# A change to a kernel

A Trainium2 kernel in raw Bass. Each change is traced through the code before it is run; then its result is given, and at the end why.

## The inputs

From the reference program:

~~~python
D_MODEL = 1024
BATCH = 1
SEQ = 512
DEPTH = 1
HEAD_DIM = 64
FOX_HEADS = 8
SB_HEADS = 4
POOL_GROUPS = 4
POOL_WINDOWS = (2, 4, 8, 16)
POOL_GROUP_DIM = 64
FOX_W = FOX_HEADS * HEAD_DIM
SB_W = SB_HEADS * HEAD_DIM
POOL_W = POOL_GROUPS * POOL_GROUP_DIM
D_MIX = FOX_W + POOL_W + SB_W
Q_BLOCK = 128
EPS = 1e-6
NEG = -1e30
IN_SPLITS = (
    FOX_W, FOX_W, FOX_W, FOX_W,
    FOX_HEADS,
    POOL_W, POOL_W,
    SB_W, SB_W, SB_W, SB_W,
)
D_IN = sum(IN_SPLITS)
DEPTH_2 = 2
N_A_LAYERS = DEPTH_2 // 2
N_B_LAYERS = DEPTH_2 - N_A_LAYERS
M_HEADS = 4
M_DV = D_MODEL // M_HEADS
M_DK = M_DV // 2
M_CHUNK = 64
GATE_CAP = 15.0
M_QK_W = M_HEADS * M_DK
M_V_W = M_HEADS * M_DV
M_IN_COLS = 2 * M_QK_W + 2 * M_V_W + 2 * M_HEADS
M_SPLITS = [M_QK_W, 2 * M_QK_W, 2 * M_QK_W + M_V_W, 2 * M_QK_W + 2 * M_V_W, 2 * M_QK_W + 2 * M_V_W + M_HEADS]
A_HEAD_DIM = 64
A_Q_HEADS = D_MODEL // A_HEAD_DIM
A_KV_HEADS = 4
A_GROUP = A_Q_HEADS // A_KV_HEADS
WINDOW = 128
PLE_DIM = 256
def setup_inputs(seed=0):
    out = dict(first_inputs(seed))
    for name, value in second_inputs(seed + 1).items():
        if name != "x":
            out[name + "_2"] = value
    return out
def setup_inputs(seed=0):
    import zlib
    import numpy as np
    out = dict(_drawn_inputs(seed))
    spreads = {}
    factors = {'norm_g': 4.388,
     'q_norm_g': 31.036,
     'k_norm_g': 26.308,
     'pool_scale': 22.882,
     'a_b_igate_2': 200.0,
     'a_head_norm_g_2': 200.0,
     'kv_b_2': 8.0,
     'b_b_q_2': 47.857,
     'b_sinks_2': 8.0,
     'b_b_o_2': 4.247,
     'ple_b_gate_2': 8.0,
     'a_b_fgate_2': 8.0}
    for name, (base, spread) in spreads.items():
        noise = np.random.default_rng([zlib.crc32(name.encode()), seed]).standard_normal(out[name].shape)
        drawn = base * np.exp(spread * noise) if base else spread * noise
        out[name] = __import__('jax').numpy.asarray(drawn.astype(out[name].dtype))
    for name, factor in factors.items():
        out[name] = (out[name] * factor).astype(out[name].dtype)
    return out
~~~

## The kernel

This version passes the check below. Parts that the changes do not touch are left out, as marked.

~~~python
from contextlib import ExitStack
import numpy as np
import concourse.bass as bass
from concourse import mybir
F32 = mybir.dt.float32
F32R = mybir.dt.float32r
I32 = mybir.dt.int32
BF16 = mybir.dt.bfloat16
ACT = mybir.ActivationFunctionType
ALU = mybir.AluOpType
P = 128
T = 512
NT = T // P
D = 1024
KD = D // P
D_FF = 4 * D
HALF_FF = D_FF // 2 // P
HD = 64
FOX_HEADS, SB_HEADS, POOL_GROUPS = 8, 4, 4
M_HEADS, M_DK, M_DV = 4, 128, 256
Q_HEADS = 16
POOL_WINDOWS = (2, 4, 8, 16)
PAD = POOL_WINDOWS[-1]
ROPE_DIM, ROPE_THETA = 16, 500000.0
ROPE_APART = 32
ALPHA = float((2 * 2) ** 0.25)
EPS, LN_EPS, CAP = 1e-6, 1e-5, 15.0
QK_SCALE = HD ** -0.5
NEG = -1e30
RAW_SLOTS, W_SLOTS = 2, 4
X_PARTS = 4
# ... lines 32 to 45 stand in the diff
PHASES += [(n.format(0), t, b, e) for n, t, b, e in _MLP]
PHASES += [("rope3", 10, 1, "act"), ("v3", 2, 1, "dve"), ("out3", 8, 1, "dve")]
PHASES += [(n.format(1), t, b, e) for n, t, b, e in _MLP]
class Phase:
    def __init__(self, first, tiles, per_tile, act_before, dve_before, reader):
        self.first, self.tiles, self.per_tile, self.reader = first, tiles, per_tile, reader
        self.blocks = int(tiles * per_tile)
        self.last = first + self.blocks
        self.act_before, self.dve_before = act_before, dve_before
        self.before = act_before if reader == "act" else dve_before
        self.bank_read = {}
def plan():
    out, block, act, dve, held = {}, 0, 0, 0, {}
    for name, tiles, per_tile, reader in PHASES:
        ph = out[name] = Phase(block, tiles, per_tile, act, dve, reader)
        ph.bank_read = dict(held)
# ... lines 62 to 68 left out
PLAN, N_BLOCKS = plan()
def constant_columns():
# ... lines 71 to 81 left out
    count = np.minimum(np.arange(PAD)[None, None, :] + 1.0, window[:, :, None])
# ... lines 83 to 95 left out
    at, cols = {}, []
    for name, a in parts.items():
        a = np.asarray(a, np.float32)
        at[name] = (sum(x.shape[1] for x in cols), a.shape[1])
# ... lines 100 to 128 left out
def build(nc, x, weights, constants, params, positions, ple_in, out):
    with ExitStack() as ctx:
        def sb(name, shape, dt=F32, where=None):
            if where is None:
                return ctx.enter_context(nc.sbuf_tensor(name, shape, dt, side="right"))
            return where.enter_context(nc.sbuf_tensor(name, shape, dt, side="left"))
        def sem(name):
            return ctx.enter_context(nc.semaphore(name))
        X = sb("X", [P, KD, T])
        A_hi = sb("A_hi", [P, KD, T], F32R, ctx)
        A_lo = sb("A_lo", [P, KD, T], F32R, ctx)
        W_raw = sb("W_raw", [P, RAW_SLOTS, KD * P])
        W_hi = sb("W_hi", [P, W_SLOTS, KD * P], F32R, ctx)
        W_lo = sb("W_lo", [P, W_SLOTS, KD * P], F32R, ctx)
        CONST = sb("CONST", [P, CONSTANTS.shape[1]])
        PARAM = sb("PARAM", [P, N_PARAMS])
        SUM, SQSUM = sb("SUM", [P, T]), sb("SQSUM", [P, T])
        SQ = sb("SQ", [P, 2, T])
# ... lines 147 to 149 left out
        SMALL = sb("SMALL", [P, 64])
# ... lines 151 to 153 left out
        HOLD, HOLD_ACT = sb("HOLD", [1, 1 + W_SLOTS]), sb("HOLD_ACT", [1, 20])
# ... lines 155 to 157 left out
        HEAD_MEAN_R = sb("HEAD_MEAN_R", [P, P], F32R)
        with ExitStack() as part:
# ... lines 160 to 176 stand in the diff
                SHARE, TO_TURN = sb("SHARE", [P, T], F32, sub), sb("TO_TURN", [P, T], F32, sub)
                MINUS_R = sb("MINUS_R", [P, 2, P], F32R, sub)
            with ExitStack() as sub:
                ATT = sb("ATT", [P, 2, PACKED], F32, sub)
            with ExitStack() as sub:
                SP_lo = sb("SP_lo", [P, 2, PACKED], F32R, sub)
# ... lines 183 to 186 left out
        with ExitStack() as part:
# ... lines 188 to 193 left out
            DEC = sb("DEC", [P, M_HEADS, PACKED], F32, part)
# ... lines 195 to 220 left out
        PS = ctx.enter_context(nc.psum_tensor("PS", [P, 8, T], F32))
        def const(name, width=None, row=slice(None), skip=0):
            at, full = CONST_AT[name]
            return CONST[row, at + skip:at + skip + (width or full)]
        def param(name, i=0, rows=slice(None)):
            at = PARAM_AT[name][0]
            return PARAM[rows, at + i:at + i + 1]
# ... lines 228 to 232 left out
        w_hi, w_lo = sem("w_hi"), sem("w_lo")
        raw_hi, raw_lo = sem("raw_hi"), sem("raw_lo")
        block_done = sem("block_done")
        sums_read = {"act": sem("sums_read_act"), "dve": sem("sums_read_dve")}
        by_act, by_dve = sums_read["act"], sums_read["dve"]
        a_hi, a_lo = sem("a_hi"), sem("a_lo")
# ... lines 239 to 242 left out
        var_ready, sd_ready = sem("var_ready"), sem("sd_ready")
        rstd_cols, rstd_ready = sem("rstd_cols"), sem("rstd_ready")
# ... lines 245 to 254 stand in the diff
        mix_ready = sem("mix_ready")
        gated = sem("gated")
# ... lines 257 to 259 left out
        qk_sq, qk_lo, qk_ms, qk_sd, qk_normed = (sem("qk_" + n) for n in ("sq", "lo", "ms", "sd", "normed"))
# ... lines 261 to 266 left out
        m_tanh, m_capped, m_soft, m_log_f, m_shifted, m_rows, m_cols_turned, m_cols = (
            sem("m_" + n) for n in ("tanh", "capped", "soft", "log_f", "shifted", "rows", "cols_turned", "cols"))
        m_spread, m_dec, m_scored, m_w, m_weighed, m_var, m_sd, m_normed, m_turned = (
            sem("m_" + n) for n in ("spread", "dec", "scored", "w", "weighed", "var", "sd", "normed", "turned"))
# ... lines 271 to 301 left out
        O_BANK, SPREAD_BANK = 1, 0
# ... lines 303 to 328 left out
        def packed(buffer, slot, j=None, skip=0, width=None):
# ... lines 330 to 365 left out
        A_STAGE = {n: i for i, n in enumerate(["norm", "mixed1", "x1", "mixed2", "ln0", "ln1", "ple0", "mixed3",
                                               "ln2", "ln3"])}
# ... lines 368 to 415 left out
        def _(pe):
            def product(phase, hi, lo, ready, ready_at, beside=None, woven=False,
# ... lines 418 to 471 left out
                def tile(i, j):
# ... lines 473 to 486 left out
                    for b in range(per):
                        slot = (ph.first + j * per + b) % W_SLOTS
                        pe.wait_ge(w_lo, i * per + (ph.first + b + 1))
                        for count, k in enumerate(order):
# ... lines 491 to 495 left out
                            first, last = at == 0, at == per * KD - 1
                            pe.matmul(PS[:, bank, :], W_hi[:, slot, w], hi[:, kk, :], start=first, stop=False)
                            pe.matmul(PS[:, bank, :], W_lo[:, slot, w], hi[:, kk, :], start=False, stop=False)
                            done = pe.matmul(PS[:, bank, :], W_hi[:, slot, w], lo[:, kk, :], start=False, stop=last)
# ... lines 500 to 507 left out
            def value_product(phase, finished):
                ph, banks = PLAN[phase], VALUE_BANKS[phase]
                def multiply(b, t, k):
                    slot, tokens = (ph.first + b) % W_SLOTS, slice(t * P, t * P + P)
                    w = slice(k % 2 * T, k % 2 * T + T)
                    if k == 0 and banks[t] in ph.bank_read:
                        reader, count = ph.bank_read[banks[t]]
                        pe.wait_ge(sums_read[reader], count)
                    out = PS[:, banks[t], :]
                    pe.matmul(out, A_hi[:, k, tokens], W_hi[:, slot, w], start=k == 0, stop=False)
                    pe.matmul(out, A_hi[:, k, tokens], W_lo[:, slot, w], start=False, stop=False)
                    return pe.matmul(out, A_lo[:, k, tokens], W_hi[:, slot, w], start=False, stop=k == KD - 1)
                for b in range(ph.tiles - 1):
                    pe.wait_ge(w_lo, ph.first + b + 1)
                    for k in (2 * b, 2 * b + 1):
                        for t in range(NT):
                            done = multiply(b, t, k)
                    done.then_inc(block_done, 1)
                b = ph.tiles - 1
                pe.wait_ge(w_lo, ph.first + b + 1)
                for t in range(NT):
# ... lines 529 to 534 stand in the diff
                    slot, tokens = (ph.first + b) % W_SLOTS, slice(t * P, t * P + P)
                    w = slice(k % 4 * 2 * P, (k % 4 + 1) * 2 * P)
                    out = PS[:, banks[t // 2], t % 2 * 2 * P:(t % 2 + 1) * 2 * P]
                    first, last = k == 0 and t % 2 == 0, k == KD - 1
                    pe.matmul(out, B_hi[:, k, tokens], W_hi[:, slot, w], start=first, stop=False, skip_group_check=True)
                    pe.matmul(out, B_hi[:, k, tokens], W_lo[:, slot, w], start=False, stop=False, skip_group_check=True)
                    return pe.matmul(out, B_lo[:, k, tokens], W_hi[:, slot, w], start=False, stop=last,
                                     skip_group_check=True)
                pe.wait_ge(w_lo, ph.first + 1)
                for t in range(NT):
                    for k in range(4):
                        done = multiply(0, t, k)
                done.then_inc(block_done, 1)
                between()
                pe.wait_ge(w_lo, ph.first + 2)
                for t in range(NT):
                    for k in range(4, KD):
                        done = multiply(1, t, k)
# ... lines 553 to 626 left out
            def head_norm(i):
                if i == 0:
                    pe.wait_ge(head_mean_in, 1)
                pe.wait_ge(qk_lo, i + 1)
                if i >= 2:
                    pe.wait_ge(qk_normed, i - 1)
                bank = PS[:, beside_bank(i), :]
                pe.matmul(bank, HEAD_MEAN_R[:], SQ_hi[:, i % 2, :], start=True, stop=False)
                pe.matmul(bank, HEAD_MEAN_R[:], SQ_lo[:, i % 2, :], start=False, stop=True).then_inc(qk_ms, 1)
# ... lines 636 to 774 left out
            def late_tile(i, bank, tiles=range(KD)):
                ph = PLAN["late1"]
                slot = (ph.first + i) % W_SLOTS
                pe.wait_ge(w_lo, ph.first + i + 1)
                for k in tiles:
                    w = slice(k * P, k * P + P)
                    pe.matmul(PS[:, bank, :], W_hi[:, slot, w], A_hi[:, k, :], start=k == 0, stop=False)
                    pe.matmul(PS[:, bank, :], W_lo[:, slot, w], A_hi[:, k, :], start=False, stop=False)
# ... lines 783 to 793 stand in the diff
                        pe.wait_ge(mix_ready, KD + FOX_HEADS // 2)
                    for j in range(NT):
                        if c == 0 and j == 2:
                            pe.wait_ge(by_act, late + 2)
# ... lines 798 to 806 left out
                def sums(h):
                    def add(part, j):
                        moving = packed(part, h % 2, j)
                        mm = pe.matmul(packed_scores(h, j), MINUS_R[:, 0, :], moving, start=False, stop=True,
                                       skip_group_check=True)
                        for i in range(j):
                            mm = pe.matmul(packed_scores(h, i, (j - i) * P), MINUS_R[:, 1, :], moving, start=False,
                                           stop=True, skip_group_check=True)
                        return mm
                    pe.wait_ge(sb_sp_hi, h + 1)
                    for j in (1, 2, 3, 0):
                        add(SP_hi, j)
                    pe.wait_ge(sb_sp_lo, h + 1)
                    for j in (1, 2):
                        add(SP_lo, j)
                    add(SP_lo, 3).then_inc(sb_summed, 1)
                    add(SP_lo, 0).then_inc(sb_summed, 1)
                def weigh(c):
                    pe.wait_ge(sb_att_later, 2 * c + 2)
                    for j in (1, 2, 3, 0):
                        if j == 0:
                            pe.wait_ge(sb_att, 2 * c + 2)
                        for h in (2 * c, 2 * c + 1):
                            half = slice(h % 2 * HD, h % 2 * HD + HD)
                            mm = pe.matmul(PS[half, 6 + c, j * P:T], V1[:, j, 4 + c, half], packed(ATT, h % 2, j),
# ... lines 832 to 844 stand in the diff
                pe.wait_ge(by_act, late + 4)
                pool_product(0)
# ... lines 847 to 854 left out
                pe.wait_ge(by_act, late + 6)
# ... lines 856 to 936 left out
            def from_a(phase, stage, beside=None, woven=False, between=None, by_halves=False, apart=False, order=range(KD)):
                product(phase, A_hi, A_lo, a_lo, KD * A_STAGE[stage], beside=beside, woven=woven,
                        between=between, by_halves=by_halves, apart=apart, order=order)
            def from_embedded(phase, beside=None, woven=False):
                product(phase, B_hi, B_lo, a_lo, KD * A_STAGE["ple0"], beside=beside, woven=woven)
            def project(l, half, i, k):
                ph = PLAN[f"proj{l}" + half]
                slot, bank = ph.first % W_SLOTS, PROJECTION_BANKS[i]
                if k == 0:
                    if i == 0:
                        pe.wait_ge(p_lo, l + 1)
                        pe.wait_ge(w_lo, ph.first + 1)
                    if bank in ph.bank_read:
                        reader, count = ph.bank_read[bank]
                        pe.wait_ge(sums_read[reader], count)
# ... lines 952 to 955 left out
                if k == 1:
                    mm.then_inc(block_done if i == ph.tiles - 1 else proj_part, 1)
            def mlp(l):
                for half, letter in enumerate("ab"):
                    from_a(f"up{l}{letter}", f"ln{2 * l}", woven=half == 0)
                    product(f"down{l}{letter}", H_hi, H_lo, h_lo, HALF_FF * (2 * l + half))
                layer_stats(2 * l + 1)
# ... lines 963 to 969 stand in the diff
            pe.wait_ge(qk_normed, 8)
            pe.wait_ge(by_act, PLAN["v1"].before)
            forgetting_attention()
            stick_breaking()
            from_a("out1", "mixed1", order=OUT1_ORDER)
# ... lines 975 to 1001 left out
        def _(act):
            own = Own(act, act_own)
            held, tables = [0], [8]
            def sums(phase, step):
                ph = PLAN[phase]
                def tile(i, j):
                    act.wait_ge(block_done, (i + 1) * int(ph.per_tile) + ph.first)
                    step(i, PS[:, j % ACC, :], ph.before + i)
                grouped(act, ph.tiles, tile, ACC)
# ... lines 1011 to 1030 left out
            def first_norm():
# ... lines 1032 to 1034 left out
                for k in range(KD):
                    if k % (KD // X_PARTS) == 0:
                        act.wait_ge(x_in[k // (KD // X_PARTS)], 16)
                    act.activation(R_hi[:, k, :], X[:, k, :], ACT.Identity, scale=param("norm_g", k)).then_inc(raw_hi, 1)
                act.dma_start(CONST[:, FIRST_CONSTANTS:], constants[:, FIRST_CONSTANTS:]).then_inc(c_rest, 16)
                for k in range(KD):
                    if k >= 3:
                        act.wait_ge(sq_added, k - 2)
                    act.activation(SQ[:, k % 2, :] if k else PS[:, 7, :], X[:, k, :], ACT.Square).then_inc(sq_ready, 1)
                act.wait_ge(p_in, 16)
                act.wait_ge(stats_done, 1)
# ... lines 1046 to 1055 stand in the diff
                if i >= 2:
                    act.wait_ge(qk_normed, i - 1)
                act.activation(MIX[:, i % 2, :], PS[:, 4 + i % 2, :], ACT.Sqrt, bias=EPS_COL[:, 0:1]).then_inc(qk_sd, 1)
            def head_squares(i):
                act.wait_ge(by_dve, i + 1)
                if i >= 2:
# ... lines 1062 to 1074 stand in the diff
                    for n in (i + 2, i + 3):
                        if n < 8:
# ... lines 1077 to 1089 stand in the diff
                    if t < NT - 1:
                        act.wait_ge(finished, t + 1)
                    else:
                        act.wait_ge(block_done, ph.last)
                    groups = dst(t).shape[1]
                    act.activation(dst(t), PS[:, VALUE_BANKS[phase][t], :].rearrange("p (g c) -> p g c", g=groups),
                                   ACT.Copy).then_inc(by_act, 1)
            def into(dst, func, bias=None):
                def step(i, bank, at):
                    b = {} if bias is None else {"bias": param(bias, i)}
                    act.activation(dst(i), bank, func, **b).then_inc(by_act, 1)
# ... lines 1101 to 1109 left out
            def forgetting_attention():
                def exponent(g, h):
                    act.wait_ge(FOX.maxed, g + 1)
                    if g:
                        act.wait_ge(FOX.turned, 2 * g + h - 1)
                    for first, i, width in fox_blocks(g):
                        at = FOX.column(i, h)
                        last = act.activation(PR[:, h, first:first + width], PS[:, score_bank(g, h), first:first + width],
                                              ACT.Exp, bias=SMALL[:, at:at + 1],
                                              accum_out=sum_columns(g // 3)[:, at:at + 1])
                    last.then_inc(FOX.exped, 1)
                def copy(g):
                    width = fox_width(g)
                    act.wait_ge(FOX.turned, 2 * g + 1)
                    if g >= 2:
                        act.wait_ge(FOX.weighed, g - 1)
                    act.activation(PT[:, 2 * (g % 2), 0:width], PS[:, 6, 0:width], ACT.Copy).then_inc(FOX.read_by_act, 1)
                for g in range(FOX.steps):
# ... lines 1128 to 1134 stand in the diff
                widen(FOX, FOX.pairs - 1)
            def window_attention():
                def mixed(p):
                    act.wait_ge(mix_ready, 3 * KD + p + 1)
                    act.activation(A_hi[:, p, :], MIX[:, 0, :], ACT.Copy).then_inc(a_hi, 1)
                def exponent(v, h):
# ... lines 1141 to 1143 left out
                    if v >= 4:
                        act.wait_ge(SWA.turned, v - 3)
# ... lines 1146 to 1174 left out
            def stick_breaking():
# ... lines 1176 to 1181 left out
                def softplus_pair(c):
# ... lines 1183 to 1191 left out
                    for h in (2 * c, 2 * c + 1):
                        z = packed(ATT, h % 2)
                        act.activation(z, z, ACT.Ln, bias=1.0).then_inc(sb_soft, 1)
                def softplus_hi(h):
                    act.wait_ge(sb_sp1, h + 1)
                    act.activation(packed(SP_hi, h % 2), packed(ATT, h % 2), ACT.Copy).then_inc(sb_sp_hi, 1)
                def late_gate_in(at, i, gates):
                    ph = PLAN["late1"]
                    act.wait_ge(block_done, ph.first + at + i + 1)
                    act.activation(G1[:, gates + i, :], PS[:, (6, 7)[(i + at // 4) % 2], :], ACT.Copy).then_inc(by_act, 1)
# ... lines 1202 to 1208 stand in the diff
                softplus_hi(1)
                late_gate_in(2, 1, 6)
                load_table(ACT.Exp)
# ... lines 1212 to 1226 left out
                    split(mixed1(k), k, 1, mix_ready, KD + k + 1)
                split(mixed1(6), 6, 1, mix_ready, KD + 5)
# ... lines 1229 to 1239 stand in the diff
                act.wait_ge(by_act, PLAN["qk2"].act_before + 1)
                act.activation(MG[:, 1, :], MG[:, 0, :], ACT.Tanh, scale=1.0 / CAP).then_inc(m_tanh, 1)
                act.wait_ge(m_capped, 1)
                fg = slice(32, 32 + M_HEADS)
                log_one_plus_exp(MG[fg, 0, :], MG[fg, 2, :]).then_inc(m_soft, 1)
                act.wait_ge(m_log_f, 1)
                act.activation(ROWS[:, 3, :], MG[fg, 1, :], ACT.Copy).then_inc(m_shifted, 1)
            def memory_columns():
# ... lines 1248 to 1250 left out
                act.activation(MCOL[:, :, 1, :], cols[:, :, 1, :], ACT.Exp, scale=-2.0).then_inc(m_cols, 1)
                act.wait_ge(m_cols, 1)
            def decays(heads):
                for h in heads:
                    act.wait_ge(m_spread, h + 1)
                    plain = spread_bank(h)
                    for j in range(NT):
# ... lines 1258 to 1260 left out
                        last = act.activation(packed(DEC, h, j, 0, P), PS[:, plain + 1, j * P:j * P + P], ACT.Exp, bias=u)
                    last.then_inc(m_dec, 1)
            def matrix_memory():
                load_table(ACT.Sqrt)
                def normed(h, half):
# ... lines 1266 to 1269 left out
                    for i in (2 * half, 2 * half + 1):
                        act.activation(H2F[:, h, i, :], memory_out(h, i), ACT.Identity,
                                       scale=SMALL[:, 12 + 4 * h + i:13 + 4 * h + i],
                                       bias=SMALL[:, 48 + i:49 + i]).then_inc(m_normed, 1)
# ... lines 1274 to 1299 left out
            def layer_norm(n, g, b, stage):
# ... lines 1301 to 1313 left out
                for k in range(KD):
# ... lines 1315 to 1318 left out
                    if k == 3:
                        act.activation(X[:, 0, :], X[:, 0, :], ACT.Identity, scale=param(g, 0),
                                       bias=param(b, 0)).then_inc(x_home, 1)
# ... lines 1322 to 1342 left out
            def embed(l):
# ... lines 1344 to 1358 left out
                for i in range(KD - 1):
                    act.wait_ge(block_done, ph.first + i + 1)
# ... lines 1361 to 1363 left out
                act.wait_ge(block_done, ph.last)
                gate(KD - 1, PS[:, HALF_BANKS[1], HALVES[1]], None)
            def rope(i, bank, at):
                if i >= 2:
                    act.wait_ge(roped, i - 1)
                for to in range(0, P, ROPE_APART):
                    rows, swapped = slice(to, to + ROPE_APART), slice(to ^ ROPE_APART, (to ^ ROPE_APART) + ROPE_APART)
                    last = act.activation(PS[rows, 4 + i % 2, :], bank[swapped], ACT.Identity,
                                          bias=param("b_rope", i, swapped))
                last.then_inc(rope_swapped, 1)
                act.activation(RAWQ[:, i % 2, :], bank, ACT.Identity, bias=param("b_rope", i)).then_inc(by_act, 1)
# ... lines 1375 to 1381 stand in the diff
                act.wait_ge(rows_zeroed, 1)
                act.wait_ge(fox_rows, 3)
# ... lines 1384 to 1394 left out
            act.wait_ge(by_dve, PLAN["out1"].before + 1)
            act.activation(X1_hi[:], X[:, 0, :], ACT.Copy).then_inc(x1_hi, 1)
# ... lines 1397 to 1432 left out
        def _(dve):
# ... lines 1434 to 1484 left out
            def first_norm():
# ... lines 1486 to 1488 left out
                    dve.scalar_tensor_tensor(out=R_lo[:, k, :], in0=X[:, k, :], scalar=param("norm_g", k),
                                             in1=R_hi[:, k, :].bitcast(F32), op0=ALU.mult,
                                             op1=ALU.subtract).then_inc(raw_lo, 1)
# ... lines 1492 to 1502 left out
                for k in range(KD):
# ... lines 1504 to 1506 left out
                    dve.scalar_tensor_tensor(out=MIX[:, k % 2, :], in0=X[:, k, :], scalar=param("norm_g", k), in1=PS[:, 6, :],
                                             op0=ALU.mult, op1=ALU.mult).then_inc(mix_ready, 1)
                    if k:
# ... lines 1510 to 1515 stand in the diff
            def running_sum(out, rows_in):
                n = out.shape[0]
                return dve.tensor_tensor_scan(out, MEAN[0:n, :], rows_in, 0.0, ALU.mult, ALU.add)
            def fox_gates():
# ... lines 1520 to 1528 left out
                for part in range(3):
                    dve.tensor_copy(FF_PART[:, part, :], FF[:, 0, :]).then_inc(fox_rows, 1)
# ... lines 1531 to 1538 left out
            def fox_qk():
                for i in range(2):
                    head_low(i)
                for i in range(8):
# ... lines 1543 to 1546 left out
                    g = GK[:, 0:1] if i < 4 else param("k_norm_g")
                    dve.scalar_tensor_tensor(out=QK[:, i, :], in0=QK[:, i, :], scalar=g, in1=inverse, op0=ALU.mult,
                                             op1=ALU.mult).then_inc(qk_normed, 1)
# ... lines 1550 to 1560 stand in the diff
                bias = PARAM[:, at:at + 2 * P].unsqueeze(1).broadcast_to([P, 2, 2 * P])
                if g == 0:
                    dve.wait_ge(v3_summed, 1)
                else:
                    dve.wait_ge(block_done, ph.last)
# ... lines 1566 to 1568 left out
            def forgetting_attention():
                def maxima(g):
# ... lines 1571 to 1573 left out
                    for n, (at, i, width) in enumerate(blocks):
                        last = dve.tensor_reduce(SMALL[:, raw_at + 2 * n:raw_at + 2 * n + 2],
# ... lines 1576 to 1614 left out
            def window_attention():
# ... lines 1616 to 1657 left out
                for g in range(2 * SWA.pairs):
# ... lines 1659 to 1669 left out
                    if c == 0 and p >= 2:
                        low_part(p - 2, stage_at, MIX[:, 0, :])
                copy(SWA.steps - 1)
                inverse(SWA.pairs - 1)
                low_part(SWA.pairs - 2, stage_at, MIX[:, 0, :])
# ... lines 1675 to 1682 stand in the diff
                for s in range(steps):
                    rows = slice(HD, P) if s == steps - 1 else slice(0, P)
                    own.wait()
                    own(dve.tensor_tensor(WIN[rows, dst, PAD:], src[rows, PAD:], src[rows, PAD - 2 ** s:PAD + T - 2 ** s],
# ... lines 1687 to 1950 left out
            def copy_constants():
                dve.wait_ge(c_rest, 16)
                dve.tensor_copy(HEAD_MEAN_R[:], const("head_mean")).then_inc(head_mean_in, 1)
                dve.tensor_copy(MINUS_R[:, 0, :], const("minus_later"))
                dve.tensor_copy(MINUS_R[:, 1, :], const("minus_one")).then_inc(minus_in, 1)
                dve.tensor_copy(IDENT_B[:], const("ident"))
# ... lines 1957 to 1963 left out
            first_norm()
            fox_qk()
# ... lines 1966 to 1972 stand in the diff
            angles()
            residual("out1", split_first=True)
            for count, k in enumerate([*range(1, KD), 0]):
                dve.wait_ge(a_hi, KD * A_STAGE["x1"] + count + 1)
                dve.tensor_tensor(A_lo[:, k, :], X[:, k, :], A_hi[:, k, :].bitcast(F32), ALU.subtract).then_inc(a_lo, 1)
# ... lines 1978 to 1993 left out
def _blocks(w):
    k, m = w.shape
    if m % P:
        w = np.concatenate([w, np.zeros((k, P - m % P), w.dtype)], 1)
        m = w.shape[1]
    return w.reshape(k // D, KD, P, m // P, P).transpose(3, 0, 2, 1, 4).reshape(-1, P, D)
def _token_blocks(w):
    k = D // w.shape[1]
    return w.reshape(KD // k, k, P, D // k).transpose(0, 2, 1, 3).reshape(KD // k, P, D)
def _columns(v):
    return np.asarray(v).reshape(-1, P).T
def lay_out(a):
    a = {k: np.asarray(v) for k, v in a.items()}
    wi = a["w_in"][0]
    edges = np.cumsum([0, 512, 512, 512, 512, 8, 256, 256, 256, 256, 256, 256])
    fq, fk, fv, fg, ff, px, pg, sq, sk, sv, sg = (wi[:, s:e] for s, e in zip(edges[:-1], edges[1:]))
    wm = a["a_w_in_2"][0]
    gates2 = np.zeros((D, P), wm.dtype)
    gates2[:, 0:4] = wm[:, 3072:3076]
    gates2[:, 32:36] = wm[:, 3076:3080]
    q_cols = np.concatenate([np.arange(h * HD, h * HD + HD) for h in Q_ORDER])
    half, rest = ROPE_DIM // 2, ROPE_DIM + ROPE_APART - ROPE_DIM // 2
# ... lines 2016 to 2023 stand in the diff
        w = a["ple_w_proj_2"][l].reshape(2, P, 2, 4, P)
        proj = w.transpose(2, 1, 3, 0, 4).reshape(2, P, D)
# ... lines 2026 to 2033 left out
    stream += list(mlp(0))
    stream += [_blocks(w) for w in (a["kv_w_2"][:, k_rope], a["b_w_q_2"][0][:, q_rope])]
    stream += [_token_blocks(a["kv_w_2"][:, 256:512]), _blocks(a["b_w_o_2"][0][q_cols])]
    stream += list(mlp(1))
    def col(v, at=0):
# ... lines 2039 to 2044 stand in the diff
    for g in range(POOL_GROUPS):
        r = slice(g % 2 * HD, g % 2 * HD + HD)
# ... lines 2047 to 2053 stand in the diff
        "head_g": _columns(a["a_head_norm_g_2"]),
        "b_rope": _columns(np.concatenate([a["kv_b_2"][k_rope], a["b_b_q_2"][0][q_rope]])),
        "b_v": np.broadcast_to(a["kv_b_2"][256:512][None, :], (P, 2 * P)), "sinks": sinks, "b_o": _columns(a["b_b_o_2"]),
        "w_pool": pool.reshape(P, -1),
# ... lines 2058 to 2084 left out
~~~

## The check

Each version is built for the chip and then run in the instruction-level simulator with its race detector on. The run must end, and the outputs must be finite and agree with the reference within bounds. A version can fail by a data race, a semaphore race, a deadlock, NaN or inf, wrong values, a read of memory that it has not written, or a refusal by the build. The simulator fills memory that was never written with NaN and refuses most reads of bytes that still belong to an earlier tile.

## Change 1, to the kernel above

~~~diff
--- before.py
+++ after.py
@@ -32,14 +32,15 @@
 WOVEN = 3
 ACC = 4
 PROJECTION_BANKS = (0, 1, 3, 7)
-VALUE_BANKS = {"v1": (4, 5, 6, 7), "v2a": (1, 2, 3, 0), "v2b": (4, 5, 6, 7), "v3": (6, 7)}
+VALUE_BANKS = {"sbv1": (0, 1, 2, 3), "v1": (4, 5, 6, 7), "v2a": (1, 2, 3, 0), "v2b": (4, 5, 6, 7), "v3": (6, 7)}
 VALUE_BANKS.update({f"proj{l}{half}": PROJECTION_BANKS for l in range(2) for half in "ab"})
 PACKED_AT = {0: 0, 1: T, 3: T + 3 * P, 2: 2 * T}
 PACKED = 2 * T + 2 * P
+SBV_TILES, SBV_WIDTH, GATE_BANK = 3, 2 * P + 8, 3
 OUT1_ORDER = (0, 1, 2, 3, 6, 7, 4, 5)
 _MLP = [("proj{0}a", 4, 0.25, "act"), ("up{0}a", 16, 1, "act"), ("down{0}a", 8, 2, "dve"), ("up{0}b", 16, 1, "act"),
         ("down{0}b", 8, 2, "dve"), ("proj{0}b", 4, 0.25, "act"), ("gate{0}", 8, 1, "dve")]
-PHASES = [("qk1", 8, 1, "dve"), ("sbfg1", 11, 1, "act"), ("v1", 4, 1, "act"),
+PHASES = [("qk1", 8, 1, "dve"), ("sbv1", 4, 0.75, "act"), ("sbfg1", 8, 1, "act"), ("v1", 4, 1, "act"),
           ("late1", 6, 1, "act"), ("out1", 8, 1, "dve"),
           ("qk2", 9, 1, "act"), ("v2a", 4, 1, "act"), ("v2b", 4, 1, "act"), ("o2", 8, 1, "act"),
           ("out2", 8, 1, "dve")]
@@ -160,17 +161,18 @@
             QK = sb("QK", [P, 8, T], F32, part)
             SBQ, SBK = sb("SBQ", [P, 2, T], F32, part), sb("SBK", [P, 2, T], F32, part)
             PX = sb("PX", [P, 2, PAD + T], F32, part)
-            with ExitStack() as sub:
-                SQ_hi, SQ_lo = sb("SQ_hi", [P, 2, T], F32R, sub), sb("SQ_lo", [P, 2, T], F32R, sub)
             V1 = sb("V1", [P, NT, 6, P], F32, part)
             with ExitStack() as sub:
                 R_hi, R_lo = sb("R_hi", [P, KD, T], F32R, sub), sb("R_lo", [P, KD, T], F32R, sub)
                 RSTD = sb("RSTD", [P, T], F32, sub)
+                sb("BESIDE_GATES", [P, P // NT * 8], F32, sub)
+                SQ_hi, SQ_lo = sb("SQ_hi", [P, 2, T], F32R, sub), sb("SQ_lo", [P, 2, T], F32R, sub)
             G1 = sb("G1", [P, 8, T], F32, part)
             WIN, POOLED = sb("WIN", [P, 2, PAD + T], F32, part), MIX
             with ExitStack() as sub:
                 NEG_C = sb("NEG_C", [P, FOX_HEADS, T], BF16, sub)
                 with ExitStack() as prelude:
+                    FFT = sb("FFT", [P, NT, P // NT], F32, prelude)
                     FF = sb("FF", [FOX_HEADS, 3, T], F32, prelude)
                     FF_PART = sb("FF_PART", [FOX_HEADS, 3, T], BF16, prelude)
                 PR, PT = sb("PR", [P, 2, T], F32, sub), sb("PT", [P, 4, T], F32, sub)
@@ -245,10 +247,9 @@
         mean_cols, mean_held, tokens_summed = sem("mean_cols"), sem("mean_held"), sem("tokens_summed")
         centred, normed, x_ready, x_home = sem("centred"), sem("normed"), sem("x_ready"), sem("x_home")
         act_own, dve_own = sem("act_own"), sem("dve_own")
-        turned = sem("turned")
+        sbv_summed, ff_zeroed, ff_turned, ff_taken = (sem(n) for n in ("sbv_summed", "ff_zeroed", "ff_turned", "ff_taken"))
         v1_summed, v2a_summed, v2b_summed = sem("v1_summed"), sem("v2a_summed"), sem("v2b_summed")
         v3_summed = sem("v3_summed")
-        v_ready = sem("v_ready")
         zeroed, hold_set = sem("zeroed"), sem("hold_set")
         ones_set = sem("ones_set")
         rows_zeroed = sem("rows_zeroed")
@@ -529,6 +530,36 @@
                     for k in (2 * b, 2 * b + 1):
                         done = multiply(b, t, k)
                     done.then_inc(block_done if t == NT - 1 else finished, 1)
+            def values_and_gates():
+                ph, stage_at = PLAN["sbv1"], KD * A_STAGE["norm"]
+                def multiply(k, t):
+                    slot, tokens = (ph.first + k // SBV_TILES) % W_SLOTS, slice(t * P, t * P + P)
+                    w = slice(k % SBV_TILES * SBV_WIDTH, (k % SBV_TILES + 1) * SBV_WIDTH)
+                    bank = VALUE_BANKS["sbv1"][t]
+                    if k == 0:
+                        reader, count = ph.bank_read[bank]
+                        pe.wait_ge(sums_read[reader], count)
+                    out = PS[:, bank, 0:SBV_WIDTH]
+                    pe.matmul(out, A_hi[:, k, tokens], W_hi[:, slot, w], start=k == 0, stop=False)
+                    pe.matmul(out, A_hi[:, k, tokens], W_lo[:, slot, w], start=False, stop=False)
+                    return pe.matmul(out, A_lo[:, k, tokens], W_hi[:, slot, w], start=False, stop=k == KD - 1)
+                for k in range(KD):
+                    pe.wait_ge(a_lo, stage_at + k + 1)
+                    if k % SBV_TILES == 0:
+                        pe.wait_ge(w_lo, ph.first + k // SBV_TILES + 1)
+                    if k // SBV_TILES == KD // SBV_TILES:
+                        continue
+                    for t in range(NT):
+                        done = multiply(k, t)
+                    if k % SBV_TILES == SBV_TILES - 1:
+                        done.then_inc(block_done, 1)
+                for t in range(NT):
+                    for k in range(KD // SBV_TILES * SBV_TILES, KD):
+                        done = multiply(k, t)
+                    done.then_inc(block_done if t == NT - 1 else sbv_summed, 1)
+            def turn_fox_gates():
+                pe.wait_ge(by_act, PLAN["sbv1"].before + NT)
+                pe.transpose(PS[:, GATE_BANK, 0:P], FFT[:].rearrange("p t c -> p (t c)"), const("ident")).then_inc(ff_turned, 1)
             def window_values(between):
                 ph, banks = PLAN["v3"], VALUE_BANKS["v3"]
                 def multiply(b, t, k):
@@ -783,11 +814,6 @@
                     done = pe.matmul(PS[:, bank, :], W_hi[:, slot, w], A_lo[:, k, :], start=False, stop=k == KD - 1)
                 if tiles[-1] == KD - 1:
                     done.then_inc(block_done, 1)
-            def turn_late_values(i):
-                pe.wait_ge(by_act, PLAN["late1"].before + 1 + i)
-                for t in range(NT):
-                    mm = pe.transpose(PS[:, 6 + i, t * P:t * P + P], SQ[:, i, t * P:t * P + P], const("ident"))
-                mm.then_inc(turned, 1)
             def stick_breaking():
                 def scores(c):
                     if c == 0:
@@ -832,13 +858,9 @@
                                            start=j == 1, stop=j == 0, skip_group_check=True)
                     mm.then_inc(sb_weighed, 1)
                 late = PLAN["late1"].before
-                turn_late_values(0)
                 scores(0)
-                turn_late_values(1)
                 pe.wait_ge(minus_in, 1)
-                pe.wait_ge(v_ready, 1)
                 late_tile(2, 6)
-                pe.wait_ge(v_ready, 2)
                 late_tile(3, 7)
                 sums(0)
                 sums(1)
@@ -963,7 +985,16 @@
             def embed(l):
                 from_a(f"gate{l}", f"ln{2 * l + 1}", woven=True, by_halves=l == 1)
             raw_product()
-            from_a("sbfg1", "norm", lambda i: [head_norm(i), head_norm(i + 1)] if i in (0, 2, 4, 6) else None)
+            values_and_gates()
+            def beside_gates(i):
+                if i == 0:
+                    turn_fox_gates()
+                if i == 1:
+                    pe.wait_ge(ff_taken, NT)
+                if i in (0, 2, 4, 6):
+                    head_norm(i)
+                    head_norm(i + 1)
+            from_a("sbfg1", "norm", beside_gates)
             pe.wait_ge(qk_normed, 8)
             value_product("v1", v1_summed)
             pe.wait_ge(fox_gates_in, 96)
@@ -1046,10 +1077,25 @@
                 act.activation(SMALL[:, RSTD_AT:RSTD_AT + NT], PS[:, 5, 0:NT], ACT.Sqrt, bias=EPS_COL[:, 0:1]).then_inc(sd_ready, 1)
                 for k in range(KD):
                     split(MIX[:, k % 2, :], k, 0, mix_ready, k + 1)
-            def take_fox_gates(bank):
-                act.activation(FF[:, 0, :], bank[0:FOX_HEADS], ACT.Identity, bias=param("b_f", 0, slice(0, FOX_HEADS))).then_inc(by_act, 1)
+            def values_and_gates():
+                ph = PLAN["sbv1"]
+                act.wait_ge(ff_zeroed, 1)
+                for t in range(NT):
+                    if t < NT - 1:
+                        act.wait_ge(sbv_summed, t + 1)
+                    else:
+                        act.wait_ge(block_done, ph.last)
+                    bank = VALUE_BANKS["sbv1"][t]
+                    act.activation(V1[:, t, NT:NT + 2, :], PS[:, bank, 0:2 * P].rearrange("p (g c) -> p g c", g=2), ACT.Copy)
+                    act.activation(FFT[:, t, 0:FOX_HEADS], PS[:, bank, 2 * P:SBV_WIDTH], ACT.Copy).then_inc(by_act, 1)
+            def take_fox_gates():
+                act.wait_ge(ff_turned, 1)
+                for t in range(NT):
+                    rows = slice(t * P // NT, t * P // NT + FOX_HEADS)
+                    act.activation(FF[:, 0, t * P:t * P + P], PS[rows, GATE_BANK, 0:P], ACT.Identity,
+                                   bias=param("b_f", 0, rows)).then_inc(ff_taken, 1)
             def fox_gates():
-                act.wait_ge(by_act, PLAN["sbfg1"].act_before + 1)
+                act.wait_ge(ff_taken, NT)
                 log_one_plus_exp(FF[:, 1, :], FF[:, 0, :]).then_inc(fox_soft, 1)
             def head_sd(i):
                 act.wait_ge(qk_ms, i + 1)
@@ -1062,13 +1108,15 @@
                     act.wait_ge(qk_ms, i - 1)
                 act.activation(SQ_hi[:, i % 2, :], QK[:, i, :], ACT.Square)
                 act.activation(PS[:, 6 + i % 2, :], QK[:, i, :], ACT.Square).then_inc(qk_sq, 1)
-            def gates_sb_pool(i, bank, at):
-                if not isinstance(i, int) or i >= 7:
-                    act.activation(G1[:, i - 7, :], bank, ACT.Copy).then_inc(by_act, 1)
-                elif i == 0:
-                    take_fox_gates(bank)
+            def gates_sb(i, bank, at):
+                if i >= 4:
+                    act.activation(G1[:, i - 4, :], bank, ACT.Copy).then_inc(by_act, 1)
+                elif i < 2:
+                    act.activation(SBQ[:, i, :], bank, ACT.Copy, scale=QK_SCALE).then_inc(by_act, 1)
                 else:
-                    sb_pool(i - 1, bank, at)
+                    act.activation(SBK[:, i - 2, :], bank, ACT.Copy).then_inc(by_act, 1)
+                if i == 1:
+                    take_fox_gates()
                 if i in (0, 2, 4, 6):
                     for n in (i, i + 1):
                         head_sd(n)
@@ -1077,13 +1125,6 @@
                             head_squares(n)
                 if i == 7:
                     fox_gates()
-            def sb_pool(i, bank, at):
-                if i < 2:
-                    act.activation(SBQ[:, i, :], bank, ACT.Copy, scale=QK_SCALE).then_inc(by_act, 1)
-                elif i < 4:
-                    act.activation(SBK[:, i - 2, :], bank, ACT.Copy).then_inc(by_act, 1)
-                else:
-                    act.activation(PX[:, i - 4, PAD:], bank, ACT.Copy).then_inc(by_act, 1)
             def token_values(phase, finished, dst):
                 ph = PLAN[phase]
                 for t in range(NT):
@@ -1128,7 +1169,7 @@
                     exponent(g, 0)
                     exponent(g, 1)
                     if g == 0:
-                        late_value(0)
+                        late_pool(0)
                     elif g % 3 == 0:
                         widen(FOX, g // 3 - 1)
                     copy(g)
@@ -1202,7 +1243,7 @@
                 def late_silu(at, gates):
                     act.wait_ge(by_act, PLAN["late1"].before + at + 2)
                     act.activation(G1[:, gates:gates + 2, :], G1[:, gates:gates + 2, :], ACT.Silu).then_inc(late_gates, 1)
-                late_value(1)
+                late_pool(1)
                 softplus_pair(0)
                 softplus_hi(0)
                 late_gate_in(2, 0, 6)
@@ -1229,11 +1270,10 @@
                 late_silu(4, 4)
                 for k, count in ((7, 6), (4, 7), (5, 8)):
                     split(mixed1(k), k, 1, mix_ready, KD + count)
-            def late_value(i):
+            def late_pool(i):
                 ph = PLAN["late1"]
-                act.wait_ge(qk_ms, 8)
                 act.wait_ge(block_done, ph.first + i + 1)
-                act.activation(SQ[:, i, :], PS[:, (SPREAD_BANK, 2)[i], :], ACT.Copy).then_inc(by_act, 1)
+                act.activation(PX[:, i, PAD:], PS[:, (SPREAD_BANK, 2)[i], :], ACT.Copy).then_inc(by_act, 1)
             def memory_gates_in(bank):
                 act.activation(MG[:, 0, :], bank[0:36], ACT.Identity, bias=param("b_gates", 0, slice(0, 36))).then_inc(by_act, 1)
             def memory_gates():
@@ -1375,7 +1415,8 @@
             first_norm()
             for n in (0, 1):
                 head_squares(n)
-            sums("sbfg1", gates_sb_pool)
+            values_and_gates()
+            sums("sbfg1", gates_sb)
             act.wait_ge(by_act, PLAN["v1"].before)
             act.activation(G1[:, 0:4, :], G1[:, 0:4, :], ACT.Silu).then_inc(late_gates, 1)
             def fox_gate_rows():
@@ -1510,6 +1551,7 @@
                         low_part(k - 1, 0, MIX[:, (k - 1) % 2, :])
                 low_part(KD - 1, 0, MIX[:, (KD - 1) % 2, :])
                 scaled_qk(KD - 1)
+                dve.memset(FFT[:], 0.0).then_inc(ff_zeroed, 1)
             def scaled_qk(i):
                 dve.wait_ge(block_done, i + 1)
                 dve.tensor_tensor(QK[:, i, :], PS[:, i % ACC, :], RSTD[:], ALU.mult).then_inc(by_dve, 1)
@@ -1550,11 +1592,6 @@
                     if i in (0, 2, 4):
                         head_low(i + 2)
                         head_low(i + 3)
-            def store_late_values():
-                for i in range(2):
-                    dve.wait_ge(turned, i + 1)
-                    dve.tensor_copy(V1[:, :, NT + i, :],
-                                    PS[:, 6 + i, :].rearrange("p (t f) -> p t f", t=NT)).then_inc(v_ready, 1)
             def window_values(g):
                 ph = PLAN["v3"]
                 at = PARAM_AT["b_v"][0]
@@ -1675,8 +1712,8 @@
                 mix(SWA.pairs - 1)
                 low_part(SWA.pairs - 1, stage_at, MIX[:, 0, :])
             def pool(c):
+                dve.wait_ge(by_act, PLAN["late1"].before + c + 1)
                 if c == 0:
-                    dve.wait_ge(by_act, PLAN["sbfg1"].act_before + 7)
                     own(dve.memset(WIN[:, :, 0:PAD], 0.0))
                 src, dst = PX[:, c, :], 0
                 steps = POOL_WINDOWS[2 * c + 1].bit_length() - 1
@@ -1966,7 +2003,6 @@
             fox_gates()
             dve.wait_ge(late_gates, 1)
             forgetting_attention()
-            store_late_values()
             pool(0)
             stick_breaking()
             own.wait()
@@ -2016,8 +2052,13 @@
     in_head = np.concatenate([np.arange(0, half), np.arange(ROPE_DIM, rest), np.arange(half, ROPE_DIM), np.arange(rest, HD)])
     q_rope = np.concatenate([h * HD + in_head for h in Q_ORDER])
     k_rope = np.concatenate([h * HD + in_head for h in range(256 // HD)])
-    stream = [_blocks(w) for w in (fq, fk, ff, sq, sk, px, fg)] + [_token_blocks(fv)]
-    stream += [_blocks(w) for w in (sv, sg, pg, a["w_out"][0], gates2, wm[:, 0:1024])]
+    values = np.zeros((SBV_TILES * SBV_TILES * P, SBV_WIDTH), wi.dtype)
+    values[:D] = np.concatenate([sv, ff], 1)
+    values = values.reshape(SBV_TILES, SBV_TILES, P, SBV_WIDTH).transpose(0, 2, 1, 3).reshape(SBV_TILES, P, -1)
+    values = np.concatenate([values, np.zeros((SBV_TILES, P, D - values.shape[2]), wi.dtype)], 2)
+    stream = [_blocks(w) for w in (fq, fk)] + [values]
+    stream += [_blocks(w) for w in (sq, sk, fg)] + [_token_blocks(fv)]
+    stream += [_blocks(w) for w in (px, sg, pg, a["w_out"][0], gates2, wm[:, 0:1024])]
     stream += [_token_blocks(wm[:, 1024:1536]), _token_blocks(wm[:, 1536:2048])]
     stream += [_blocks(w) for w in (wm[:, 2048:3072], a["a_w_out_2"][0])]
     def mlp(l):
@@ -2039,6 +2080,7 @@
         c = np.zeros((P, 1), np.float32)
         c[at:at + v.size, 0] = v
         return c
+    b_f = sum(col(a["b_f"][0], t * P // NT) for t in range(NT))
     b_gates = col(a["a_b_igate_2"][0])
     b_gates[32:36, 0] = a["a_b_fgate_2"][0]
     pool = np.zeros((P, 2, P), np.float32)
@@ -2047,7 +2089,7 @@
         pool[r, g // 2, r] = a["w_pool"][0, g]
     sinks = np.broadcast_to(a["b_sinks_2"][0][np.array(Q_ORDER)][None, :], (P, Q_HEADS))
     parts = {
-        "norm_g": _columns(a["norm_g"]), "b_f": col(a["b_f"][0]),
+        "norm_g": _columns(a["norm_g"]), "b_f": b_f,
         "q_norm_g": np.concatenate([a["q_norm_g"][0]] * 2)[:, None],
         "k_norm_g": np.concatenate([a["k_norm_g"][0]] * 2)[:, None],
         "pool_scale": _columns(a["pool_scale"]), "b_gates": np.concatenate([b_gates, b_gates], 1),
~~~

### Trace

1. Hunks in order.
   - Plan: new phase `sbv1` (4 tiles, 0.75 block each, banks 0-3); `sbfg1` shrinks from 11 tiles to 8; `SBV_WIDTH` = 264, `GATE_BANK` = 3.
   - SBUF: `SQ_hi`/`SQ_lo` move behind `RSTD` after a 1 KiB filler; `FFT` is added before `FF`.
   - Semaphores: `turned` and `v_ready` go; `sbv_summed`, `ff_zeroed`, `ff_turned`, `ff_taken` come.
   - PE: `values_and_gates`, `turn_fox_gates`, `beside_gates` are new; `turn_late_values` and its waits go.
   - ACT: value and gate copies, `take_fox_gates`, `gates_sb`; `late_pool` replaces `late_value` and writes `PX`.
   - DVE: `FFT` memset; `store_late_values` goes; `pool(c)` waits on `late1`.
   - Host: packed `values` stream, reordered blocks, `b_f` at rows 0, 32, 64, 96.

2. Do stream and plan agree? Previously `ff, sq, sk, px, fg` gave 1+2+2+2+4 = 11, v1 gave 4, and `sv, sg, pg` gave 6: 21. Now there are 3 value blocks, `sq, sk, fg` 8, v1 4, and `px, sg, pg` 6: 21. `int(4 * 0.75)` is 3. `values` is 1152 x 264, reshaped to (3,3,128,264) and then (3,128,792), padded to 1024. Tile k sits in block k//3 at columns (k%3)*264, which is the PE slice. Tiles 6 and 7 are in block 2 at 0 and 264; the ninth is zero and never used. The layouts match.

3. Running the PE loop: k = 0 waits `a_lo` 1 and `w_lo` first+1; block 0 releases after k = 2 and block 1 after k = 5. At k = 6 and 7 only the waits run, then the token loop computes both, t = 0..2 raising `sbv_summed` and t = 3 `block_done`. That is three releases for three blocks. An output is 264 fp32 = 1056 bytes, inside a 2 KiB bank, with one `start` per bank. Accumulation groups do not share a bank.

4. Could k = 0 overwrite `qk1` sums? `pe.wait_ge(sums_read[reader], count)` covers banks 0-3 through the DVE counts of `scaled_qk`, up to 8. Could that stall in a cycle? DVE reaches `scaled_qk(7)` after `low_part(7)`, which depends on the ACT splits and not on the new phase. No cycle here.

5. Left-side addresses, counted from the end of `V1`:
   - `R_hi` 0-16384, `R_lo` to 32768, `RSTD` to 34816, filler to 35840, `SQ_hi` to 39936, `SQ_lo` to 44032.
   - Overlay: `G1` to 16384, `WIN` to 20608, `NEG_C` to 28800, `FFT` to 29312, `FF` to 35456, `FF_PART` to 38528.
   - After the prelude: `PR` 28800-32896, `PT` to 41088, `SHARE` to 43136, `TO_TURN` to 45184, `MINUS_R` to 46208.

   `MINUS_R`, filled early by `copy_constants`, starts 1152 bytes above `SQ_lo`. Any early fill of `TO_TURN` is not printed.

6. Do the overlays race? `FFT` lies in `R_lo` tile 6; its memset follows `scaled_qk(7)`, which waits `block_done` 8, so PE has finished `R_lo`. `FF[:, 1]` reaches into `RSTD`; ACT writes it at i = 7, after `head_squares(7)` waited `by_dve` 8, the last `RSTD` read. `FF[:, 2]` covers `RSTD` and the filler only. `FF_PART` does overlap `SQ_hi`, but DVE writes it after `fox_qk`, whose eight normalisations use ACT roots gated by `qk_ms` 8. `PR` and `PT` come later still. The collisions are separated in time.

7. `V1` values are written without an increment, followed by the `FFT` copy with `by_act`. The Trainium skill calls ScalarE's queue strict FIFO, and the increment sits on a later engine instruction. `turn_fox_gates` waits `before + NT`, so both sets are finished before PE's transpose and, later, `weigh`. Groups 4 and 5 of `V1` match `V1[:, j, 4 + c, half]`.

8. Transpose: `FFT` is [128, 4, 32], flattened to 128 columns; columns 8-31 are zeros from `ff_zeroed`, so no NaN enters. Gate f of token tile t comes out at row 32t+f. ACT reads rows 32t..32t+8 with the bias on the same rows and writes `FF` rows 0-8; legal quadrant starts, the same partition shift `rope` makes on ACT. Host `b_f` fills those rows.

9. The identity operand: is `const("ident")` loaded by then? `turn_fox_gates` precedes PE's own `head_mean_in` wait. DVE's `copy_constants` waits `c_rest`; its call is in unprinted lines, but `fox_qk` cannot finish without it. If it comes before the `FFT` memset, the chain DVE, `ff_zeroed`, ACT, `by_act`, PE orders the load. If the identity is in the first constants, the wait is unnecessary. Nothing printed contradicts either.

10. Bank 3: `sbv1` tile 3 is read before the transpose by `by_act`; ACT then reads the transpose and raises `ff_taken` four times. PE waits for 4 in `beside_gates(1)`, before `sbfg1` tile 3 writes bank 3. Does this form a cycle? ACT calls `take_fox_gates` in step 1 after waiting for `block_done` of tile 1. If `beside(1)` ran before PE's tile 1 increment, both would stop; if it runs after, ACT proceeds. The call site within `product` is left out. The earlier `head_norm` uses permit either place, so the printed lines do not show a cycle.

11. Removed waits: `turn_late_values(0)` used to wait `late+1` before scores. `packed_scores` for j = 0 may use bank 0, which `late_pool(0)` reads. That read is at g = 0 on ACT, ahead of later exponents; `scores(0)` keeps `mix_ready` at `KD + 4`, which requires all attention pairs. Bank 2 keeps `by_act late + 2` at j = 2. Banks 6 and 7 lose only the transposes and their readers. The dropped ACT `qk_ms` 8 was already met in `head_sd(7)`.

12. Pool: ACT writes `PX` tile i and raises `by_act`; DVE `pool(c)` waits `late + c + 1`, with the padding columns outside the copied range. ACT reaches `late_pool(0)` in g = 0 and `late_pool(1)` at the start of stick breaking, neither waiting on `pool`. The six `late1` counts are unchanged. `gates_sb` compares `i >= 4`; eight tiles already had integer indices for the `i == 7` test.

13. Weighing: arithmetic, aliases and counts hold. The riskiest new access is the bank 3 transpose, closed by `pe.wait_ge(ff_taken, NT)` provided `beside(1)` follows tile 1's increment; the remaining exposure is a hang there. The forecast is a pass.

Verdict before the run: it passes the check (chance of passing: 77 in 100).

### Result

The version passed the check. It also gave the right result on a Trainium2 chip.

## Why change 1 passed

A near version failed with a data race:

~~~text
RaceCondition: Single-core race (core 0)
WRITE(V1) without proper synchronization with prior op READ(SQ_hi) which is DVE instruction #59, but this WRITE is only synchronized with DVE instructions through #57.
Prior Instruction I-8975 : DVE TensorTensor wait:S[qk_sq]>=2 out=[dt.float32r@SQ_lo_set+512:[[1024, 128], [1, 512]]] in=[dt.float32@PS_set+3584:[[4096, 128], [1, 512]], dt.float32@SQ_hi_set+512:[[1024, 128], [1, 512]]] op=AluOpType.subtract  update:S[qk_lo]++1
Current Instruction I-7319 : ACT Activation wait:S[sbv_summed]>=1 out=[dt.float32@V1_set+512:[[3072, 128], [1, 256]]] in=[dt.float32@PS_set:[[4096, 128], [1, 256]], 0, 1, 0] func=ActivationFunctionType.Copy 
~~~

From that version to this one:

~~~diff
--- before.py
+++ after.py
@@ -162,10 +162,10 @@
             SBQ, SBK = sb("SBQ", [P, 2, T], F32, part), sb("SBK", [P, 2, T], F32, part)
             PX = sb("PX", [P, 2, PAD + T], F32, part)
-            with ExitStack() as sub:
-                SQ_hi, SQ_lo = sb("SQ_hi", [P, 2, T], F32R, sub), sb("SQ_lo", [P, 2, T], F32R, sub)
             V1 = sb("V1", [P, NT, 6, P], F32, part)
             with ExitStack() as sub:
                 R_hi, R_lo = sb("R_hi", [P, KD, T], F32R, sub), sb("R_lo", [P, KD, T], F32R, sub)
                 RSTD = sb("RSTD", [P, T], F32, sub)
+                sb("BESIDE_GATES", [P, P // NT * 8], F32, sub)
+                SQ_hi, SQ_lo = sb("SQ_hi", [P, 2, T], F32R, sub), sb("SQ_lo", [P, 2, T], F32R, sub)
             G1 = sb("G1", [P, 8, T], F32, part)
             WIN, POOLED = sb("WIN", [P, 2, PAD + T], F32, part), MIX
@@ -173,6 +173,6 @@
                 NEG_C = sb("NEG_C", [P, FOX_HEADS, T], BF16, sub)
                 with ExitStack() as prelude:
+                    FFT = sb("FFT", [P, NT, P // NT], F32, prelude)
                     FF = sb("FF", [FOX_HEADS, 3, T], F32, prelude)
-                    FFT = sb("FFT", [P, NT, P // NT], F32, prelude)
                     FF_PART = sb("FF_PART", [FOX_HEADS, 3, T], BF16, prelude)
                 PR, PT = sb("PR", [P, 2, T], F32, sub), sb("PT", [P, 4, T], F32, sub)
~~~

The easiest place to break is the new early write of `V1`. ACT now runs `act.activation(V1[:, t, NT:NT + 2, :], ...)` before `sums("sbfg1", gates_sb)`, while DVE may still be in `head_low`.

In the near version `SQ_hi` and `SQ_lo` were opened and closed just before `V1`, so `V1` starts where `SQ_hi` starts on the left side, with `SQ_lo` 4096 bytes above and still inside the range of `V1`. The new write to token tile 0 of `V1` (groups 4 and 5) covers bytes 2048 to 3072 there; `SQ_hi` slot 1 covers 2048 to 4096. The message names that pair: the ACT write `V1_set+512` after DVE #59, which reads `SQ_hi_set+512`, ordered only through #57. Instruction #57 is likely the `FFT` memset, because ACT waits `ff_zeroed`; `sbv_summed` says nothing about `head_low(1)`.

Before the change the overlap was safe: ACT wrote `V1` from `v1` products, which PE starts after `pe.wait_ge(qk_normed, 8)`, and `store_late_values` came after `fox_qk` on DVE.

Here `SQ_hi, SQ_lo` are opened after `V1`, behind `RSTD` and `BESIDE_GATES`, so `V1` shares no byte with them. The 1 KiB filler puts `SQ_hi` at 35840 past the end of `V1`, above the end of `FF` at 35456. The rule, from the code and message: where buffers share bytes, a compute write to one needs a wait or an explicit drain that covers the other's last reader on every engine.

The trace in hindsight. The forecast was right. Step 5 placed `SQ_hi` and `SQ_lo` beyond the end of `V1`, which is the deciding fact, but never said that this removes their overlap with `V1`. Step 7 checked the readers of `V1` and not who held its bytes before, so the near fault was not named. Step 6 did close the overlays of `FFT`, `FF` and `FF_PART`. Step 4 rested on the left-out lines that fill `bank_read`. Step 9 rested on the unprinted call of `copy_constants`, and step 10 on the left-out place of `beside` in `product`. The pass settles both for the simulator: no race on the identity and no hang at `ff_taken`.

To carry over. When a write is moved earlier in a kernel whose scoped buffers share bytes, check which buffer held the destination bytes before, and whether the writer's waits cover that buffer's last reader on every engine.
